# A change to a kernel

A Trainium2 kernel in raw Bass. Each change is traced through the code before it is run; then its result is given, and at the end why.

## The inputs

From the reference program:

~~~python
D_MODEL = 1024
BATCH = 1
SEQ = 256
DEPTH = 4
CHUNK = 64
N_MIXERS = 3
HEAD_DIM = 64
N_HEADS = D_MODEL // HEAD_DIM
D_FF = -(-8 * D_MODEL // (3 * 256)) * 256
RMS_EPS = 1e-6
ROPE_THETA = 10000.0
RW_DECAY_LORA = max(32, int(round(1.8 * D_MODEL ** 0.5 / 32)) * 32)
RW_AAA_LORA = max(32, int(round(1.8 * D_MODEL ** 0.5 / 32)) * 32)
RW_MV_LORA = max(32, int(round(1.3 * D_MODEL ** 0.5 / 32)) * 32)
RW_GATE_LORA = max(32, int(round(0.6 * D_MODEL ** 0.8 / 32)) * 32)
RW_GN_EPS = HEAD_DIM * 1e-5
SB_QBLOCK = 128
DS_TOPK_MAX = 256
DS_IDX_HEADS = 8
DS_IDX_DIM = 64
DS_QBLOCK = CHUNK
DS_IN_WIDTH = 3 * D_MODEL + DS_IDX_HEADS * DS_IDX_DIM + DS_IDX_DIM + DS_IDX_HEADS
N_RWKV = (DEPTH + 2) // 3
N_SB = (DEPTH + 1) // 3
N_DSA = DEPTH // 3
DEPTH_2 = 2
GRID_W = 64
CTX_LEN = 256
EPS = 1e-6
N_MOD = 9
D_FF_2 = 2816
CONV_A_W = 256
CONV_A_K = 3
SGU_W = 256
SGU_GROUPS = 4
SGU_GROUP_W = SGU_W // SGU_GROUPS
CHUNK_2 = 128
DA_HEADS = 4
DA_HEAD_DIM = 64
CONF_W = 256
def setup_inputs(seed=0):
    out = dict(first_inputs(seed))
    for name, value in second_inputs(seed + 1).items():
        if name != "x":
            out[name + "_2"] = value
    return out
def setup_inputs(seed=0):
    import zlib
    import numpy as np
    out = dict(_drawn_inputs(seed))
    spreads = {}
    factors = {'norm_mix': 3.098,
     'norm_ffn': 3.861,
     'rw_w1': 8.0,
     'rw_w2': 8.0,
     'rw_a0': 3.478,
     'rw_v0': 8.0,
     'rw_v1': 3.573,
     'rw_v2': 3.525,
     'rw_k_k': 5.325,
     'rw_k_a': 3.224,
     'rw_ln_w': 7.197,
     'rw_ln_b': 7.513,
     'ds_q_norm': 8.0,
     'ds_k_norm': 8.0,
     'norm_g_2': 4.588,
     'sgu_b_2': 56.1,
     'lam_p_2': 3.077,
     'subln_g_2': 200.0,
     'conf_db_2': 64.0,
     'conf_ln_g_2': 200.0,
     'conf_ln_b_2': 200.0,
     'final_g_2': 23.686}
    for name, (base, spread) in spreads.items():
        noise = np.random.default_rng([zlib.crc32(name.encode()), seed]).standard_normal(out[name].shape)
        drawn = base * np.exp(spread * noise) if base else spread * noise
        out[name] = jnp.asarray(drawn.astype(out[name].dtype))
    for name, factor in factors.items():
        out[name] = (out[name] * factor).astype(out[name].dtype)
    return out
~~~

## The kernel

This version passes the check below. Parts that the changes do not touch are left out, as marked.

~~~python
from contextlib import ExitStack, contextmanager
import numpy as np
import concourse.bass as bass
import concourse.mybir as mybir
F32 = mybir.dt.float32
F32R = mybir.dt.float32r
ACT = mybir.ActivationFunctionType
ALU = mybir.AluOpType
AX_X = mybir.AxisListType.X
P = 128
S = 256
TT = S // P
D = 1024
C = D // P
# ... lines 15 to 30 left out
RING = 4
KPAN = 8
D2 = 2
N_MOD = 9
# ... lines 35 to 38 left out
CF_W, CF_K = 256, 31
# ... lines 40 to 49 left out
class Counts:
    def __init__(self):
        self.seen = {}
        self.turns = {}
    def at(self, eng, sem):
        return self.seen.get((sem, name_of(eng)), 0)
    def start(self, eng, sem, value):
        self.seen[sem, name_of(eng)] = value
    def after(self, eng, sem, n=1):
        have = self.at(eng, sem) + n
        self.start(eng, sem, have)
        if (sem, name_of(eng)) in self.turns:
            i, per = self.turns[sem, name_of(eng)]
            assert have > 0
            return i * per + have
        return have if have > 0 else None
    @contextmanager
    def repeat(self, eng, n, per):
# ... lines 68 to 72 left out
        for sem, k in per.items():
            assert self.at(eng, sem) == at[sem] + k
# ... lines 75 to 85 stand in the diff
        self.n_panels = steps * self.pps
        self.n_tiles = 0 if direct else steps * self.tiles
def dense(name, w, col, n_out, operand, kc=C, tokens_out=False):
# ... lines 89 to 94 stand in the diff
    p = np.arange(P)[:, None]
    f = np.arange(P)[None, :]
# ... lines 97 to 136 left out
    at, cols, n = {}, [], 0
    for name, a in parts.items():
        a = np.asarray(a, np.float32)
        at[name] = (n, a.shape[1])
# ... lines 141 to 144 left out
    rows, at, n = [], {}, 0
# ... lines 146 to 148 left out
        at[name] = n
# ... lines 150 to 153 left out
    rows, at, n = [], {}, 0
    for name, k in (("conv_a_w_2", CA_K * D2), ("conf_dw_2", CF_K * D2), ("conf_db_2", D2),
                    ("conf_ln_g_2", D2), ("conf_ln_b_2", D2)):
        at[name] = n
# ... lines 158 to 160 left out
def build(nc, a, out, CONST_AT):
    VEC_ROWS, VAT, NV = vector_rows()
    VEC2_ROWS, V2AT, NV2 = vector_rows_256()
# ... lines 164 to 168 left out
    with ExitStack() as ctx:
        place = [-(-nc.sbuf_base // 64) * 64]
        def sb(name, cols, dt=F32, at=None):
            off = place[0] if at is None else at
            t = nc.alloc_sbuf_tensor_at(name, [P, cols], dt, offset=off)
            if at is None:
                place[0] += -(-cols * 4 // 64) * 64
            return t
        def sem(name):
            return ctx.enter_context(nc.semaphore(name))
        def v3(t, n=S):
            return t[:, :].rearrange("p (c t) -> p c t", t=n)
        SLOT = KPAN * P
        AW = S + 64
        raw = [sb(f"raw{i}", SLOT) for i in range(RING)]
        whi = [sb(f"whi{i}", SLOT, F32R) for i in range(RING)]
        wlo = [sb(f"wlo{i}", SLOT, F32R) for i in range(RING)]
        ada_raw = [sb(f"ada_raw{i}", SLOT, at=place[0] - (2 * RING - i) * SLOT * 4) for i in range(2 * RING)]
        X = sb("X", C * S)
# ... lines 188 to 190 left out
        AH, AL = sb("AH", C * AW, F32R), sb("AL", C * S, F32R)
        VEC = sb("VEC", C * AW, at=a_at)
        place[0] += 64
        cst = sb("cst", sum(n for _, n in CONST_AT.values()))
        VEC2 = sb("VEC2", 2 * NV2)
        VEC3 = sb("VEC3", 12)
        ones = sb("ones", P)
        eps = sb("eps", 2)
        STD = sb("STD", S)
# ... lines 200 to 204 left out
        W = []
# ... lines 206 to 212 left out
        SQSUM, SQLAST = (sb(f"sq{k}", S, at=w_at[5] + (C // 2 + k) * S * 4) for k in range(2))
# ... lines 214 to 221 left out
        bank = [ctx.enter_context(nc.psum_tensor(f"bank{i}", [P, 512], F32)) for i in range(8)]
        def const(name):
            o, n = CONST_AT[name]
            return cst[:, o:o + n]
        VEC_v, VEC2_v = v3(VEC, AW)[:, :, AW - NV:AW], v3(VEC2, NV2)
        def vec(name, row, c):
            return VEC_v[:, c, VAT[name] + row:VAT[name] + row + 1]
        def vec_b(name, row):
            return VEC_v[:, :, VAT[name] + row:VAT[name] + row + 1].to_broadcast([P, C, S])
        counts = Counts()
        after, repeat = counts.after, counts.repeat
# ... lines 233 to 238 stand in the diff
        hi_ready = sem("hi_ready")
        lo_ready = sem("lo_ready")
        panels_done = sem("panels_done")
        bank_free = sem("bank_free")
        operand_ready = sem("operand_ready")
        consts_set = sem("consts_set")
        vec_turned = sem("vec_turned")
        vec_ready = sem("vec_ready")
        x_turned = sem("x_turned")
        x_ready = sem("x_ready")
        squares_ready = sem("squares_ready")
        partial_squares = sem("partial_squares")
        last_square = sem("last_square")
        scaled_taken = sem("scaled_taken")
        gate_ready = sem("gate_ready")
        sums_ready = sem("sums_ready")
        std_ready = sem("std_ready")
        silu_ready = sem("silu_ready")
        hidden_ready = sem("hidden_ready")
        dve_step = sem("dve_step")
        act_step = sem("act_step")
# ... lines 260 to 307 left out
        h_ready = sem("h_ready")
        hi_part = sem("hi_part")
# ... lines 310 to 337 left out
        AH_v, AL_v = v3(AH, AW), v3(AL)
        A = (AH_v[:, :, 0:S], AL_v)
# ... lines 340 to 343 left out
        G = {}
        order = []
        def plan(g):
            g.p0 = sum(x.n_panels for x in order)
# ... lines 348 to 360 stand in the diff
            elif layer % 3 == 1:
                for j, n in enumerate("qkv"):
                    plan(dense(f"sb.{n}", a["sb_w_qkv"][0], j * D, D, A, tokens_out=n == "v"))
# ... lines 364 to 371 left out
        BRANCH = {"a": (0, CA_W), "b": (2, SG_W), "c": (4, DA_W), "d": (8, CF_W)}
# ... lines 373 to 390 left out
        for l in range(D2):
            for s in "xc":
                plan_ffn(f"f1{l}{s}", a["ffn1_w1_2"][l], 0, a["ffn1_w3_2"][l], 0, a["ffn1_w2_2"][l], A_SHIFTED)
            for s in "cx":
# ... lines 395 to 404 stand in the diff
            full = g.steps // g.body
            first = 1 if peel or any(counts.at(eng, x) < 0 for x in per) else 0
# ... lines 407 to 416 left out
            for s in range(begin, g.steps):
# ... lines 418 to 423 stand in the diff
            k = rnd % ADA_SETS
            return (raw[j], raw_landed[j]) if k == 0 else (ada_raw[(k - 1) * RING + j], ada_landed[(k - 1) * RING + j])
# ... lines 426 to 430 left out
        def sp_direct(sp, name):
# ... lines 432 to 435 left out
            for rnd in range(ADA_GROUPS):
                if rnd == 1:
                    sp.wait_ge(panels_done, before)
                for j in range(RING):
# ... lines 440 to 444 left out
                    dst, landed = ada_slot(rnd, j)
# ... lines 446 to 448 left out
        def sp_panels(sp, name):
# ... lines 450 to 452 left out
            def step(s, j):
                for k in range(g.pps):
                    slot = (g.p0 + j * g.pps + k) % RING
# ... lines 456 to 464 left out
        def pool_panels(pool, name):
            g = G[name]
            def step(s, j):
                for k, (_, _, _, nk, _, _) in enumerate(g.panels):
                    slot = (g.p0 + j * g.pps + k) % RING
# ... lines 470 to 474 left out
        def act_round(act, g, q):
            slot, n = (g.p0 + q) % RING, g.panels[q % g.pps][3] * g.width
            act.wait_ge(raw_landed[slot], after(act, raw_landed[slot], 16))
            act.activation(whi[slot][:, 0:n], raw[slot][:, 0:n], ACT.Copy).then_inc(hi_ready, 1)
        def act_panels(act, name, work=None, by_hand=False, then=None):
# ... lines 480 to 515 left out
        high_made, low_made = [0], [0]
        SCALED, SQUARE = bank[5][:, 0:S], bank[5][:, S:2 * S]
        def chunks_until(own, s):
            return s if own or s == 0 else s + 1
        def act_high_parts(act, name, until):
            f = FFN[name]
            for c in range(high_made[0], until):
                xc = f.x[:, c * S:(c + 1) * S]
                if c == C - 1:
# ... lines 525 to 530 stand in the diff
                act.activation(AH_v[:, c, 0:S], xc, ACT.Copy, scale=f.gain(c)).then_inc(hi_part, 1)
                if c == C - 1:
# ... lines 533 to 541 stand in the diff
                    done = scaled_taken if c < C - 2 else partial_squares
                    dve.wait_ge(scaled_taken, after(dve, scaled_taken))
                    dve.tensor_tensor(SQSUM[:, :], SQUARE, SQSUM[:, :], ALU.add).then_inc(done, 1)
            low_made[0] = max(low_made[0], until)
        def dve_shift_columns(dve, name):
# ... lines 547 to 550 left out
            dve.tensor_copy(AH_v[:, :, S:S + 1], m).then_inc(dve_step, 1)
# ... lines 552 to 574 left out
        def pe_panels(pe, name, fills=1, by_hand=False, chunked=False, chunk_ready=operand_ready, after_first=None):
# ... lines 576 to 583 left out
            def tokens_step(s, j):
                for k, (_, _, k0, nk, _, (oh, ol)) in enumerate(g.panels):
                    slot = (g.p0 + j * g.pps + k) % RING
# ... lines 587 to 625 left out
        def dve_tiles(dve, name, take, per=None, by_hand=False):
            g = G[name]
            def step(s, j):
                dve.wait_ge(panels_done, after(dve, panels_done, g.pps))
                take(s, j, [bank[(g.t0 + j * g.tiles + t) % RING] for t in range(g.tiles)])
            if by_hand:
                return lambda s: step(s, s % g.body)
            steps_of(dve, g, {panels_done: g.body * g.pps, **{k: v * g.body for k, v in (per or {}).items()}}, step)
            dve.wait_ge(bank_free, tiles_of(name))
        def take_copy(dve, dst, scale=None):
            def take(s, j, banks):
                o = dst[:, bass.ds(s * S, S)]
                if scale is None:
                    dve.tensor_copy(o, banks[0][:, 0:S]).then_inc(bank_free, 1)
                else:
                    dve.tensor_scalar(o, banks[0][:, 0:S], scale, None, ALU.mult).then_inc(bank_free, 1)
            return take
# ... lines 643 to 656 left out
        def split(dve, src, dst=None):
            hi, lo = dst or A
            n = src.shape[1] // S
            src = src[:, :].rearrange("p (c t) -> p c t", t=S)
            dve.tensor_copy(hi[:, 0:n], src).then_inc(dve_step, 1)
            dve.wait_ge(dve_step, after(dve, dve_step))
            dve.tensor_tensor(lo[:, 0:n], src, hi[:, 0:n], ALU.subtract).then_inc(operand_ready, 1)
            dve.wait_ge(operand_ready, after(dve, operand_ready))
        def act_norm(act, x, h=None, shift=None):
            act_squares(act, x, C)
            squared[0] = 0
            act.wait_ge(sums_ready, after(act, sums_ready))
            act.activation(STD[:, :], bank[4][:, 0:S], ACT.Sqrt, bias=eps[:, 0:1], scale=1.0 / D).then_inc(std_ready, 1)
            if h is None:
                return
            for c in range(C):
                o, i = AH_v[:, c, 0:S], h[:, c * S:(c + 1) * S]
                act.wait_ge(h_ready, after(act, h_ready))
                if shift:
                    act.activation(o, i, ACT.Identity, bias=shift(c)).then_inc(hi_part, 1)
                else:
                    act.activation(o, i, ACT.Copy).then_inc(hi_part, 1)
        def pe_norm(pe):
            for c in range(C):
                pe.wait_ge(squares_ready, after(pe, squares_ready))
                mm = pe.matmul(bank[4][:, 0:S], ones[:, :], W[8][:, c * S:(c + 1) * S], start=c == 0, stop=c == C - 1)
            mm.then_inc(sums_ready, 1)
        def dve_norm(dve, x, gain, h, shift=None, to_operand=True):
# ... lines 685 to 710 left out
        def tiles_of(name):
            return G[name].t0 + G[name].n_tiles
        FFN = {}
        class GatedUnit:
            def __init__(self, name, x, gain, after_own=True, shift=None, out_gate=None):
                self.name, self.x, self.gain, self.after_own = name, x, gain, after_own
                self.shift, self.out_gate = shift, out_gate
                FFN[name] = self
        def act_ffn(act, name):
# ... lines 720 to 722 left out
            def gate(s, j, k):
                if k == 0 and isinstance(s, int) and s == 0:
                    act.wait_ge(sums_ready, after(act, sums_ready))
                    act.activation(STD[:, :], bank[4][:, 0:S], ACT.Sqrt, bias=eps[:, 0:1], scale=1.0 / D).then_inc(std_ready, 1)
                if k == 1:
# ... lines 728 to 731 left out
                    else:
                        op = act.activation(silu[j % 2][:, :], g_in, ACT.Silu, bias=offset[:, j % 2:j % 2 + 1])
# ... lines 734 to 746 stand in the diff
            f = FFN[name]
            dve_low_parts(dve, name, C)
            low_made[0] = 0
            dve.wait_ge(operand_ready, after(dve, operand_ready, C))
            dve.wait_ge(std_ready, after(dve, std_ready))
            dve.reciprocal(RSTD[:, :], STD[:, :]).then_inc(dve_step, 1)
            dve.wait_ge(dve_step, after(dve, dve_step))
            hidden, up = bank[5][:, 0:S], bank[5][:, S:2 * S]
            g = G[f"{name}.up"]
            def step(s, j):
                banks = [bank[(g.t0 + j * g.tiles + t) % RING] for t in range(g.tiles)]
                b = j % 2
                dve.wait_ge(panels_done, after(dve, panels_done))
# ... lines 760 to 794 left out
            return op
        def act_inverse_root(act, t):
# ... lines 797 to 802 stand in the diff
        WEND = sb("WEND", C * NCH)
        Q4 = 512
# ... lines 805 to 817 left out
        both = [sb(f"both{l}", N_MOD * C * 2) for l in range(D2)]
# ... lines 819 to 825 left out
        def sp_lora(sp, j):
            for t, w, n in ((lw1, "rw_w1", L_W), (la1, "rw_a1", L_A), (lg1, "rw_g1", L_G)):
                sp.dma_start(t[:, :].rearrange("p (c m) -> p c m", m=n),
                                            a[w][j].rearrange("(c p) m -> p c m", p=P)).then_inc(lora_landed, 16)
            sp.dma_start(lwa2[0:64, :], a["rw_w2"][j]).then_inc(lora_landed, 16)
            sp.dma_start(lwa2[64:128, :], a["rw_a2"][j]).then_inc(lora_landed, 16)
            sp.dma_start(lg2[:, :], a["rw_g2"][j][0:P, :]).then_inc(lora_landed, 16)
            sp.dma_start(lgv2[0:32, :], a["rw_g2"][j][P:L_G, :]).then_inc(lora_landed, 16)
            if j:
                sp.dma_start(lv1[:, :].rearrange("p (c m) -> p c m", m=L_V),
                                            a["rw_v1"][j - 1].rearrange("(c p) m -> p c m", p=P)).then_inc(lora_landed, 16)
                sp.dma_start(lgv2[32:64, :], a["rw_v2"][j - 1]).then_inc(lora_landed, 16)
# ... lines 838 to 868 left out
        def act_lora(act, part, j):
# ... lines 870 to 881 left out
            dst = {"w": RW_CUM, "a": RW_A, "v": RW_XA, "g": RW_G}[name]
            for t in range(C):
                act.wait_ge(lora_out, after(act, lora_out))
                o, i = dst[:, t * S:(t + 1) * S], bank[4 + t % 4][:, 0:S]
                if name == "g":
                    op = act.activation(o, i, ACT.Copy)
                else:
# ... lines 889 to 899 stand in the diff
            act_panels(act, f"rw{layer}.v")
            for part in parts[2:]:
# ... lines 902 to 905 left out
            act.activation(RW_CUM[:, :], RW_XB[:, :], ACT.Exp, scale=-DECAY).then_inc(exp_ready, 1)
            act.activation(RW_XB[:, :], RW_XB[:, :], ACT.Exp, scale=DECAY).then_inc(exp_ready, 1)
            act_ada_rows(act, bank[0], ADA_FIRST)
            act_ada_place(act, layer // 3, bank[0], 0, ADA_FIRST)
            for ch in range(NCH):
                for k, t in enumerate((VT, BT, CT)):
                    act.wait_ge(turned_ready, after(act, turned_ready))
                    act.activation(t, bank[5 + k % 2][:, :], ACT.Copy).then_inc(turned_taken, 1)
# ... lines 914 to 967 left out
        def pe_scan(pe, layer):
# ... lines 969 to 1047 left out
                    mm.then_inc(chunk_out, 1)
            assert visits[0] == NCH * VISITS
# ... lines 1050 to 1057 stand in the diff
            pe_lora(pe, parts[1])
            pe_panels(pe, f"rw{layer}.v")
# ... lines 1060 to 1065 stand in the diff
            pe_scan(pe, layer)
            pe_heads(pe, const("headones"), RW_Y)
            pe_heads(pe, const("headones"), RW_D)
            pe_panels(pe, f"rw{layer}.out")
        def dve_scan(dve, layer):
# ... lines 1071 to 1078 left out
            for ch in range(NCH):
# ... lines 1080 to 1101 left out
                for k, h in enumerate(HALF):
# ... lines 1103 to 1109 left out
                    if ch:
                        dve.tensor_tensor(STATE[:, h], STATE[:, h], src, ALU.add).then_inc(dve_step, 1)
# ... lines 1112 to 1116 left out
            y.then_inc(head_in, 1)
            dve.wait_ge(head_in, after(dve, head_in))
# ... lines 1119 to 1143 stand in the diff
            dve.wait_ge(lora_in, after(dve, lora_in))
            op = mixed(2, RW_XA)
# ... lines 1146 to 1154 left out
            mixed(5, RW_XB).then_inc(lora_in, 1)
# ... lines 1156 to 1158 left out
            if layer:
# ... lines 1160 to 1163 left out
                dve.tensor_tensor(RW_D[:, :], RW_D[:, :], RW_XA[:, :], ALU.mult).then_inc(dve_step, 1)
# ... lines 1165 to 1167 left out
            dve.tensor_tensor(v3(kk), v3(RW_K), vec_b("rw_k_k", j), ALU.mult).then_inc(dve_step, 1)
# ... lines 1169 to 1172 left out
            dve.scalar_tensor_tensor(v3(t), v3(RW_A), -1.0, vec_b("rw_k_a", j), ALU.add, ALU.mult).then_inc(dve_step, 1)
            dve.wait_ge(dve_step, after(dve, dve_step))
            dve.scalar_tensor_tensor(RW_K[:, :], t[:, :], 1.0, RW_K[:, :], ALU.add, ALU.mult).then_inc(dve_step, 1)
            dve.wait_ge(dve_step, after(dve, dve_step))
# ... lines 1177 to 1182 stand in the diff
            op.then_inc(decay_ready, 1)
            dve.wait_ge(decay_ready, after(dve, decay_ready))
            dve.tensor_tensor(b[:, :], RW_R[:, :], RW_K[:, :], ALU.mult).then_inc(dve_step, 1)
            dve.wait_ge(dve_step, after(dve, dve_step))
            dve.tensor_tensor(v3(b), v3(b), vec_b("rw_r_k", j), ALU.mult).then_inc(head_in, 1)
# ... lines 1188 to 1233 left out
        SB_N = SB_AT[TT]
# ... lines 1235 to 1239 left out
        SB_BANK = (4, 5, 2, 3)
# ... lines 1241 to 1332 left out
                dve.tensor_tensor(SB_MASKED[b], SB_SP[b], const("earlier"), ALU.mult).then_inc(later_in, 1)
# ... lines 1334 to 1343 left out
                dve.tensor_tensor(o, o, const("earlier"), ALU.mult).then_inc(att_ready, 1)
# ... lines 1345 to 1512 left out
        def dve_ds(dve, layer):
# ... lines 1514 to 1639 left out
                    store(hd - 1)
            store(H - 1)
# ... lines 1642 to 1648 stand in the diff
            if name == "rw_mix":
                return t.rearrange("a b d -> (a b) d")
            if name == "rw_r_k":
                return t.rearrange("a h d -> a (h d)")
            if name == "b_ada_2":
                return t.rearrange("l (n d) -> (l n) d", d=D)
            if name in ("norm_g_2", "conv_a_w_2", "conf_dw_2"):
                return t.rearrange("l k d -> (l k) d")
# ... lines 1657 to 1677 stand in the diff
                    for tt in range(TT):
                        o = (c % 2) * S + tt * P
                        mm = pe.transpose(bank[b][:, o:o + P], src[:, tt * D + c * P:tt * D + (c + 1) * P], const("ident"))
                mm.then_inc(x_turned, 1)
        def pe_setup(pe):
# ... lines 1683 to 1718 stand in the diff
                tt, half = k // 2, k % 2
                for q in range(4):
# ... lines 1721 to 1728 left out
        def sp_out(sp):
            for tt in range(TT):
                sp.wait_ge(out_ready, after(sp, out_ready, 2))
                sp.dma_start(out[0, tt * P:(tt + 1) * P, :], OUTROWS[:, tt * D:(tt + 1) * D]).then_inc(out_landed, 16)
            sp.wait_ge(out_landed, after(sp, out_landed, 16 * TT))
        STREAM = {"x": X, "c": CTX}
# ... lines 1735 to 1744 stand in the diff
            op.then_inc(cond_ready, 1)
        def act_lambda(act):
            act.wait_ge(lam_sums, after(act, lam_sums))
            act.activation(LAM[:, 0:2], bank[6][:, 0:2], ACT.Exp).then_inc(lam_exp, 1)
        def pe_lambda(pe):
            pe.wait_ge(lam_in, after(pe, lam_in))
            pe.matmul(bank[6][:, 0:2], const("headones"), LAM[:, 2:4], start=True, stop=True).then_inc(lam_sums, 1)
# ... lines 1752 to 1761 left out
        def dve_modulation(dve, l):
# ... lines 1763 to 1765 left out
            bias = VEC_v[:, :, row:row + N_MOD].rearrange("p c n -> p n c")
            for k, s in enumerate("xc"):
# ... lines 1768 to 1770 left out
                for n in range(3):
                    g = VAT["norm_g_2"] + 3 * l + n
                    dve.scalar_tensor_tensor(
                        GAIN[l, s][:, n * C:(n + 1) * C], m[:, (3 * n + 1) * C:(3 * n + 2) * C], 1.0,
                        VEC_v[:, :, g], ALU.add, ALU.mult).then_inc(dve_step, 1)
# ... lines 1776 to 1784 left out
        def gain(l, s, n):
            return lambda c: GAIN[l, s][:, n * C + c:n * C + c + 1]
        def norm_ffn_gain(layer):
# ... lines 1788 to 1793 stand in the diff
                if (l, s) in FULL:
                    GatedUnit(f"f2{l}{s}", STREAM[s], gain(l, s, 2), True, mod_gate(l, s, 6), mod_gate(l, s, 8))
# ... lines 1796 to 1836 left out
        DP = [[W[6][:, (2 * b + m) * HS:(2 * b + m + 1) * HS] for m in range(2)] for b in range(2)]
# ... lines 1838 to 2306 left out
        def dve_second(dve):
# ... lines 2308 to 2319 left out
            dve.memset(eps[:, 1:2], 0.0).then_inc(turn_in, 1)
            dve.wait_ge(turn_in, after(dve, turn_in))
            dve_turn_out(dve)
        block = ctx.enter_context(nc.Block())
        FIRST = [f"rw{0}", "sb", "ds", f"rw{3}"]
# ... lines 2325 to 2332 stand in the diff
                    sp_lora(sp, 1)
                if g.name == "ffn3.down":
# ... lines 2335 to 2343 left out
        def _(pool):
            for g in order:
                if not g.direct:
# ... lines 2347 to 2356 stand in the diff
            act.wait_ge(bank_free, tiles_of("ffn0.down"))
            act_sb(act)
            act.wait_ge(bank_free, tiles_of("sb.out"))
            act_ffn_all(act, "ffn1")
            act.wait_ge(bank_free, tiles_of("ffn1.down"))
            act_ds(act)
            act.wait_ge(bank_free, tiles_of("ds.out"))
            act_ffn_all(act, "ffn2")
            act.wait_ge(bank_free, tiles_of("ffn2.down"))
            act_rwkv(act, 3)
            act.wait_ge(bank_free, tiles_of("rw3.out"))
# ... lines 2368 to 2397 left out
    table, at = constants()
# ... lines 2399 to 2406 left out
~~~

## The check

Each version is built for the chip and then run in the instruction-level simulator with its race detector on. The run must end, and the outputs must be finite and agree with the reference within bounds. A version can fail by a data race, a semaphore race, a deadlock, NaN or inf, wrong values, a read of memory that it has not written, or a refusal by the build. The simulator fills memory that was never written with NaN and refuses most reads of bytes that still belong to an earlier tile.

## Change 1, to the kernel above

~~~diff
--- before.py
+++ after.py
@@ -75,11 +75,12 @@
             self.start(eng, sem, at[sem] + n * k)
             del self.turns[sem, name_of(eng)]
 class Projection:
-    def __init__(self, name, steps, panels, tokens_out=False, direct=False):
+    def __init__(self, name, steps, panels, tokens_out=False, direct=False, by_chunk=False):
         self.name, self.steps, self.panels = name, steps, panels
         self.tokens_out = tokens_out
-        self.width = S if tokens_out else P
+        self.width = S if tokens_out else D if by_chunk else P
         self.direct = direct
+        self.by_chunk = by_chunk
         self.pps = len(panels)
         self.tiles = TT if tokens_out else 1 + max(p[4] for p in panels)
         self.body = RING // self.tiles
@@ -89,6 +90,8 @@
     deep, width = (KPAN * P // S, S) if tokens_out else (KPAN, P)
     groups = [(k0, min(deep, kc - k0)) for k0 in range(0, kc, deep)]
     return Projection(name, n_out // width, [(w, col, k0, nk, 0, operand) for k0, nk in groups], tokens_out)
+def by_chunk(name, w, operand):
+    return Projection(name, C, [(w, 0, 0, 1, 0, operand)], by_chunk=True)
 def pair(name, w_a, col_a, kc_a, w_b, col_b, kc_b, n_out, operand_a, operand_b):
     return Projection(name, n_out // P, [(w_a, col_a, 0, kc_a, 0, operand_a), (w_b, col_b, 0, kc_b, 1, operand_b)])
 def constants():
@@ -233,6 +236,12 @@
         const_landed = sem("const_landed")
         rows_landed = sem("rows_landed")
         x_rows_landed = sem("x_rows_landed")
+        rows2_landed = sem("rows2_landed")
+        const_rest_landed = sem("const_rest_landed")
+        diag_ready = sem("diag_ready")
+        rstd_ready = sem("rstd_ready")
+        h_copied = sem("h_copied")
+        mixed_ready = sem("mixed_ready")
         lora_landed = sem("lora_landed")
         raw_landed = [sem(f"raw_landed{i}") for i in range(RING)]
         ada_landed = [sem(f"ada_landed{i}") for i in range((ADA_SETS - 1) * RING)]
@@ -348,13 +357,15 @@
             g.t0 = sum(x.n_tiles for x in order)
             order.append(g)
             G[g.name] = g
+        def entire(name, w, operand):
+            return dense(name, w, 0, D, operand)
         def plan_ffn(name, w_gate, gate_col, w_up, up_col, w_down, operand=A):
             plan(pair(f"{name}.up", w_gate, gate_col, C, w_up, up_col, C, F, operand, operand))
             plan(dense(f"{name}.down", w_down, 0, D, HID, kc=FC))
         for layer in range(DEPTH):
             if layer % 3 == 0:
                 for j, n in enumerate("rkv"):
-                    plan(dense(f"rw{layer}.{n}", a["rw_w_rkv"][layer // 3, j], 0, D, A))
+                    plan((by_chunk if n == "r" else entire)(f"rw{layer}.{n}", a["rw_w_rkv"][layer // 3, j], A))
                 plan(Projection(f"ada{layer // 3}", ADA_GROUPS * RING // ADA_SETS,
                                 [(a["w_ada_2"][layer // 3], 0, 0, C, 0, None)], direct=True))
                 plan(dense(f"rw{layer}.out", a["rw_w_out"][layer // 3], 0, D, OUT))
@@ -395,10 +406,10 @@
                 plan_mix(l, s)
                 if (l, s) in FULL:
                     plan_ffn(f"f2{l}{s}", a["ffn2_w1_2"][l], 0, a["ffn2_w3_2"][l], 0, a["ffn2_w2_2"][l], A_SHIFTED)
-        NORM_AFTER = {n: (X, True) for n in ("ffn0.down", "ffn1.down", "ffn2.down", "f21x.down")}
+        NORM_AFTER = {n: (X, True) for n in ("ffn0.down", "ffn1.down", "f21x.down")}
         NORM_AFTER |= {n: (CTX, True) for n in ("f10c.down", "f11c.down")}
         NORM_AFTER |= {n: (X, False) for n in ("f20c.down", "mix1c.v")}
-        SPLIT_AFTER = {"rw0.out": "ffn0", "sb.out": "ffn1", "ds.out": "ffn2", "rw3.out": "ffn3", "ffn3.down": "f10x",
+        SPLIT_AFTER = {"rw0.out": "ffn0", "sb.out": "ffn1", "ds.out": "ffn2", "ffn2.down": "rw3", "rw3.out": "ffn3", "ffn3.down": "f10x",
                        "f10x.down": "f10c", "mix0c.o": "f20c", "mix0x.o": "f20x", "f20x.down": "f11x",
                        "f11x.down": "f11c", "mix1x.o": "f21x"}
         def steps_of(eng, g, per, step, peel=False, last_straight=False):
@@ -418,6 +429,9 @@
                 step(s, s % g.body)
         def load_panel(sp, g, s, slot, k=0):
             w, col, k0, nk, _, _ = g.panels[k]
+            if g.by_chunk:
+                sp.dma_start(raw[slot][:, 0:D], w[bass.ds(s * P, P), :]).then_inc(raw_landed[slot], 16)
+                return
             src = w[k0 * P:(k0 + nk) * P, bass.ds(s * g.width + col, g.width)].rearrange("(c p) m -> p c m", p=P)
             sp.dma_start(raw[slot][:, 0:nk * g.width].rearrange("p (c m) -> p c m", m=g.width), src).then_inc(raw_landed[slot], 16)
         def ada_slot(rnd, j):
@@ -525,6 +539,10 @@
                     act.wait_ge(partial_squares, after(act, partial_squares))
                 elif c:
                     act.wait_ge(scaled_taken, after(act, scaled_taken))
+                if f.gain is None:
+                    dst, made = (SQLAST[:, :], last_square) if c == C - 1 else (SQUARE, hi_part)
+                    act.activation(dst, xc, ACT.Square).then_inc(made, 1)
+                    continue
                 act.activation(SCALED, xc, ACT.Copy, scale=f.gain(c))
                 if c < C - 1:
                     act.activation(SQUARE, xc, ACT.Square)
@@ -533,9 +551,11 @@
                     act.activation(SQLAST[:, :], xc, ACT.Square).then_inc(last_square, 1)
             high_made[0] = max(high_made[0], until)
         def dve_low_parts(dve, name, until):
-            for c in range(low_made[0], until):
+            only_squares = FFN[name].gain is None
+            for c in range(low_made[0], min(until, C - 1) if only_squares else until):
                 dve.wait_ge(hi_part, after(dve, hi_part))
-                dve.tensor_tensor(AL_v[:, c, :], SCALED, AH_v[:, c, 0:S], ALU.subtract).then_inc(operand_ready, 1)
+                if not only_squares:
+                    dve.tensor_tensor(AL_v[:, c, :], SCALED, AH_v[:, c, 0:S], ALU.subtract).then_inc(operand_ready, 1)
                 if c == 0:
                     dve.tensor_copy(SQSUM[:, :], SQUARE).then_inc(scaled_taken, 1)
                 elif c < C - 1:
@@ -734,13 +754,13 @@
                     op.then_inc(silu_ready, 1)
             gate.per = {gate_ready: 2}
             act_panels(act, f"{name}.up", then=gate)
+        def pe_norm_sums(pe):
+            for k, (t, made) in enumerate(((SQSUM, partial_squares), (SQLAST, last_square))):
+                pe.wait_ge(made, after(pe, made))
+                mm = pe.matmul(bank[4][:, 0:S], ones[:, :], t[:, :], start=k == 0, stop=k == 1)
+            mm.then_inc(sums_ready, 1)
         def pe_ffn(pe, name):
-            def norm_sums():
-                for k, (t, made) in enumerate(((SQSUM, partial_squares), (SQLAST, last_square))):
-                    pe.wait_ge(made, after(pe, made))
-                    mm = pe.matmul(bank[4][:, 0:S], ones[:, :], t[:, :], start=k == 0, stop=k == 1)
-                mm.then_inc(sums_ready, 1)
-            pe_panels(pe, f"{name}.up", chunked=True, after_first=norm_sums)
+            pe_panels(pe, f"{name}.up", chunked=True, after_first=lambda: pe_norm_sums(pe))
         def pe_ffn_down(pe, name, by_hand=False):
             return pe_panels(pe, f"{name}.down", chunked=True, chunk_ready=hidden_ready, by_hand=by_hand)
         def dve_ffn(dve, name):
@@ -797,6 +817,7 @@
             act.activation(t, t, ACT.Ln).then_inc(act_step, 1)
             act.wait_ge(act_step, after(act, act_step))
             act.activation(t, t, ACT.Exp, scale=-0.5).then_inc(root_ready, 1)
+        offset = sb("offset", 4)
         RW_H, RW_D, RW_XA, RW_XB, RW_R, RW_K, RW_A, RW_CUM, RW_G = W[0], W[1], W[2], CTX, W[3], W[4], W[6], W[7], W[8]
         RW_Q, RW_P, RW_B, RW_C, RW_Y, RW_BONUS = W[3], W[0], W[1], W[4], W[6], W[2]
         lora_wa, lora_g, lora_gv = silu[0], silu[1], hid
@@ -889,11 +910,88 @@
                     b = vec("rw_v0", 0, t) if name == "v" else vec(f"rw_{name}0", j, t)
                     op = act.activation(o, i, ACT.Sigmoid, bias=b)
                 op.then_inc(lora_taken, 1)
+        RW_RSTD = bank[6][:, 0:S]
+        def rw_h(c):
+            return bank[5][:, (c % 2) * S:(c % 2 + 1) * S]
+        def rw_mixed(c):
+            return bank[7][:, (c % 2) * S:(c % 2 + 1) * S]
+        def act_entry(act, layer):
+            if layer:
+                act_high_parts(act, "rw3", C)
+                high_made[0] = 0
+                act.wait_ge(sums_ready, after(act, sums_ready))
+                act.activation(STD[:, :], bank[4][:, 0:S], ACT.Sqrt, bias=eps[:, 0:1], scale=1.0 / D).then_inc(std_ready, 1)
+            tile = act_panels(act, f"rw{layer}.r", by_hand=True)
+            def high(c):
+                act.wait_ge(mixed_ready, after(act, mixed_ready))
+                act.activation(AH_v[:, c, 0:S], rw_mixed(c), ACT.Copy).then_inc(hi_part, 1)
+            for c in range(C):
+                if layer == 0 and c < RING:
+                    act_round(act, order[0], c)
+                act.wait_ge(h_ready, after(act, h_ready))
+                act.activation(RW_H[:, c * S:(c + 1) * S], rw_h(c), ACT.Copy).then_inc(h_copied, 1)
+                if c:
+                    high(c - 1)
+                if c >= 4:
+                    tile(c - 4)
+            high(C - 1)
+            for s in range(C - 4, C):
+                tile(s)
+        def pe_entry(pe, layer):
+            if layer:
+                pe_norm_sums(pe)
+            g = G[f"rw{layer}.r"]
+            oh, ol = g.panels[0][5]
+            assert g.t0 % RING == 0
+            pe.wait_ge(x_ready if layer == 0 else bank_free, 4 if layer == 0 else g.t0)
+            counts.start(pe, bank_free, g.t0 + g.n_tiles - RING)
+            for k in range(C):
+                slot = (g.p0 + k) % RING
+                pe.wait_ge(lo_ready, after(pe, lo_ready))
+                pe.wait_ge(operand_ready, after(pe, operand_ready))
+                for t in range(C):
+                    ps = bank[t // 2][:, (t % 2) * S:(t % 2 + 1) * S]
+                    wh, wl = (w[slot][:, t * P:(t + 1) * P] for w in (whi, wlo))
+                    for n, (w, o) in enumerate(((wh, oh), (wh, ol), (wl, oh))):
+                        mm = pe.matmul(ps, w, o[:, k, :], start=k == n == 0, stop=k == C - 1 and n == 2)
+                mm.then_inc(panels_done, 1)
+        def dve_entry(dve, layer):
+            if layer:
+                dve_low_parts(dve, "rw3", C)
+                low_made[0] = 0
+                dve.wait_ge(std_ready, after(dve, std_ready))
+                dve.reciprocal(RW_RSTD, STD[:, :]).then_inc(dve_step, 1)
+                dve.wait_ge(dve_step, after(dve, dve_step))
+            else:
+                dve.wait_ge(rstd_ready, after(dve, rstd_ready))
+            for i in range(C + 2):
+                if i < C:
+                    dve.scalar_tensor_tensor(rw_h(i), X[:, i * S:(i + 1) * S], vec("norm_mix", layer, i), RW_RSTD,
+                                             ALU.mult, ALU.mult).then_inc(h_ready, 1)
+                if 1 <= i <= C:
+                    c, o = i - 1, (i - 1) * S
+                    dve.wait_ge(h_copied, after(dve, h_copied))
+                    dve.tensor_scalar(RW_D[:, o:o + 1], rw_h(c)[:, 0:1], -1.0, None, ALU.mult)
+                    dve.tensor_tensor(RW_D[:, o + 1:o + S], rw_h(c)[:, 0:S - 1], RW_H[:, o + 1:o + S],
+                                      ALU.subtract).then_inc(dve_step, 1)
+                    dve.wait_ge(dve_step, after(dve, dve_step))
+                    dve.scalar_tensor_tensor(rw_mixed(c), RW_D[:, o:o + S], vec("rw_mix", 2 * layer, c), rw_h(c),
+                                             ALU.mult, ALU.add).then_inc(mixed_ready, 1)
+                if i >= 2:
+                    c = i - 2
+                    dve.wait_ge(hi_part, after(dve, hi_part))
+                    dve.tensor_tensor(AL_v[:, c, :], rw_mixed(c), AH_v[:, c, 0:S], ALU.subtract).then_inc(operand_ready, 1)
+        def dve_take_r(dve, layer):
+            dve.wait_ge(panels_done, after(dve, panels_done, C))
+            for b in range(RING):
+                dve.tensor_copy(RW_R[:, b * 2 * S:(b + 1) * 2 * S], bank[b][:, :]).then_inc(bank_free, 2)
+            dve.wait_ge(bank_free, tiles_of(f"rw{layer}.r"))
         def act_rwkv(act, layer):
             j = layer // 3
             parts = lora_parts(layer)
-            act_norm(act, X)
-            act_panels(act, f"rw{layer}.r")
+            act_entry(act, layer)
+            if layer == 0:
+                act_cond(act)
             act_lora(act, parts[0], j)
             act_panels(act, f"rw{layer}.k")
             act_lora(act, parts[1], j)
@@ -1050,8 +1148,9 @@
             pe.wait_ge(ada_ready, after(pe, ada_ready))
         def pe_rwkv(pe, layer):
             parts = lora_parts(layer)
-            pe_norm(pe)
-            pe_panels(pe, f"rw{layer}.r")
+            pe_entry(pe, layer)
+            if layer == 0:
+                pe_small_tables(pe)
             pe.wait_ge(lora_landed, after(pe, lora_landed, 16 * (9 if layer else 7)))
             pe_lora(pe, parts[0], first=True)
             pe_panels(pe, f"rw{layer}.k")
@@ -1060,6 +1159,8 @@
             for part in parts[2:]:
                 pe_lora(pe, part)
             pe.wait_ge(lora_taken, after(pe, lora_taken, 4))
+            if layer == 0:
+                pe.wait_ge(const_rest_landed, after(pe, const_rest_landed, 16))
             pe_heads(pe, const("headones"), RW_D)
             pe_heads(pe, const("headones"), RW_D)
             pe_ada_start(pe, layer)
@@ -1119,25 +1220,20 @@
         def dve_rwkv(dve, layer):
             j = layer // 3
             V = rw_values(layer)
-            dve_norm(dve, X, lambda c: vec("norm_mix", layer, c), RW_H, to_operand=False)
-            h, d = v3(RW_H), v3(RW_D)
-            dve.tensor_scalar(d[:, :, 0:1], h[:, :, 0:1], -1.0, None, ALU.mult)
-            dve.tensor_tensor(d[:, :, 1:S], h[:, :, 0:S - 1], h[:, :, 1:S], ALU.subtract).then_inc(dve_step, 1)
-            dve.wait_ge(dve_step, after(dve, dve_step))
+            dve_entry(dve, layer)
             def mixed(k, dst):
                 for c in range(C):
                     cs = slice(c * S, (c + 1) * S)
                     op = dve.scalar_tensor_tensor(dst[:, cs], RW_D[:, cs], vec("rw_mix", 6 * j + k, c), RW_H[:, cs],
                                                   ALU.mult, ALU.add)
                 return op
-            mixed(0, RW_XA).then_inc(dve_step, 1)
-            dve.wait_ge(dve_step, after(dve, dve_step))
-            split(dve, RW_XA)
             mixed(3, RW_XB).then_inc(lora_in, 1)
             dve.wait_ge(lora_in, after(dve, lora_in))
             mixed(1, RW_XA).then_inc(dve_step, 1)
             dve.wait_ge(dve_step, after(dve, dve_step))
-            dve_tiles(dve, f"rw{layer}.r", take_copy(dve, RW_R))
+            if layer == 0:
+                dve_small_tables(dve)
+            dve_take_r(dve, layer)
             split(dve, RW_XA)
             dve.wait_ge(lora_mid, after(dve, lora_mid))
             mixed(4, RW_XB).then_inc(lora_in, 1)
@@ -1177,6 +1273,8 @@
             dve_heads(dve, lambda s, ps: dve.tensor_scalar(t[:, s], ps, KK_MIN, None, ALU.max)).then_inc(head_taken, 1)
             dve.wait_ge(head_taken, after(dve, head_taken))
             dve.wait_ge(lora_mid, after(dve, lora_mid))
+            if layer == 0:
+                dve.wait_ge(const_rest_landed, after(dve, const_rest_landed, 16))
             for c in range(C):
                 cs = slice(c * S, (c + 1) * S)
                 op = dve.tensor_tensor_scan(RW_XB[:, cs], const("carry"), RW_CUM[:, cs], 0.0, ALU.mult, ALU.add)
@@ -1642,7 +1740,7 @@
             dve.wait_ge(att_turned, after(dve, att_turned, 4))
             split(dve, DS_O, OUT)
             dve_residual(dve, "ds.out", X)
-        ROWS, ROWS2, ROWS3, XROWS = W[0], W[1][:, 0:CF_W], W[1][:, CF_W:CF_W + P], W[2]
+        ROWS, ROWS2, ROWS3, XROWS = W[0], W[8][:, 0:CF_W], W[8][:, CF_W:CF_W + P], W[2]
         OUTROWS = W[2]
         def table_view(name):
             t = a[name]
@@ -1657,21 +1755,26 @@
             if name in ("c_ctx_2", "final_g_2"):
                 return t.rearrange("(a d) -> a d", a=1)
             return t
+        IDENT = CONST_AT["ident"][0] + CONST_AT["ident"][1]
+        assert CONST_AT["ident"][0] == 0
         def sp_setup(sp):
-            sp.dma_start(cst[:, :], a["const"]).then_inc(const_landed, 16)
+            sp.dma_start(cst[:, 0:IDENT], a["const"][:, 0:IDENT]).then_inc(const_landed, 16)
             sp.dma_start(XROWS[:, :].rearrange("p (a d) -> p a d", d=D),
                                           a["x"][0].rearrange("(a p) d -> p a d", p=P)).then_inc(x_rows_landed, 16)
             for name, at, k in VEC_ROWS:
                 sp.dma_start(ROWS[at:at + k, 0:D], table_view(name)).then_inc(rows_landed, 16)
+        def sp_small_tables(sp):
             for name, at, k in VEC2_ROWS:
-                sp.dma_start(ROWS2[at:at + k, :], table_view(name)).then_inc(rows_landed, 16)
+                sp.dma_start(ROWS2[at:at + k, :], table_view(name)).then_inc(rows2_landed, 16)
             for half in range(2):
                 o = slice(half * DH, half * DH + DH)
-                sp.dma_start(ROWS3[0:1, o], a["ds_q_norm"]).then_inc(rows_landed, 16)
-                sp.dma_start(ROWS3[1:2, o], a["ds_k_norm"]).then_inc(rows_landed, 16)
-                sp.dma_start(ROWS3[2:10, o], a["lam_p_2"].rearrange("l k d -> (l k) d")).then_inc(rows_landed, 16)
-            sp.dma_start(ROWS3[10:12, :], a["subln_g_2"]).then_inc(rows_landed, 16)
-        N_TABLES = len(VEC_ROWS) + len(VEC2_ROWS) + 7
+                sp.dma_start(ROWS3[0:1, o], a["ds_q_norm"]).then_inc(rows2_landed, 16)
+                sp.dma_start(ROWS3[1:2, o], a["ds_k_norm"]).then_inc(rows2_landed, 16)
+                sp.dma_start(ROWS3[2:10, o], a["lam_p_2"].rearrange("l k d -> (l k) d")).then_inc(rows2_landed, 16)
+            sp.dma_start(ROWS3[10:12, :], a["subln_g_2"]).then_inc(rows2_landed, 16)
+        def sp_const_rest(sp):
+            sp.dma_start(cst[:, IDENT:], a["const"][:, IDENT:]).then_inc(const_rest_landed, 16)
+        N_TABLES = len(VEC2_ROWS) + 7
         def pe_turn_in(pe, src, quarters=((0, 0), (1, 1), (2, 2), (3, 3))):
             for k, b in quarters:
                 for c in (2 * k, 2 * k + 1):
@@ -1683,36 +1786,56 @@
             pe.wait_ge(const_landed, after(pe, const_landed, 16))
             pe.wait_ge(x_rows_landed, after(pe, x_rows_landed, 16))
             pe_turn_in(pe, XROWS)
-            pe.wait_ge(rows_landed, after(pe, rows_landed, 16 * N_TABLES))
+            pe.wait_ge(rows_landed, after(pe, rows_landed, 16 * len(VEC_ROWS)))
             for c in range(C):
                 mm = pe.transpose(bank[4][:, c * NV:(c + 1) * NV], ROWS[0:NV, c * P:(c + 1) * P], const("ident")[0:NV, 0:NV])
             mm.then_inc(vec_turned, 1)
+            pe.wait_ge(consts_set, after(pe, consts_set))
+            pe.wait_ge(diag_ready, after(pe, diag_ready))
+            pe.matmul(RW_RSTD, ones[:, :], STD[:, :], start=True, stop=True).then_inc(rstd_ready, 1)
+        def pe_small_tables(pe):
+            pe.wait_ge(rows2_landed, after(pe, rows2_landed, 16 * N_TABLES))
             for c in range(2):
                 pe.transpose(bank[5][:, c * NV2:(c + 1) * NV2], ROWS2[0:NV2, c * P:(c + 1) * P], const("ident")[0:NV2, 0:NV2])
             pe.transpose(bank[5][:, 2 * NV2:2 * NV2 + 12], ROWS3[0:12, :], const("ident")[0:12, 0:12]).then_inc(vec_turned, 1)
-            pe.wait_ge(consts_set, after(pe, consts_set))
+            pe.wait_ge(vec_ready, after(pe, vec_ready, 2))
         def dve_turn_in(dve, dst, quarters=((0, 0), (1, 1), (2, 2), (3, 3))):
             for k, b in quarters:
                 dve.wait_ge(x_turned, after(dve, x_turned))
                 dve.tensor_copy(dst[:, k * 2 * S:(k + 1) * 2 * S], bank[b][:, :]).then_inc(x_ready, 1)
                 dve.wait_ge(x_ready, after(dve, x_ready))
+        X_SUMS, X_INV = offset[:, 0:TT], offset[:, TT:2 * TT]
         def dve_setup(dve):
             dve.memset(eps[:, 0:1], EPS)
             dve.memset(cond[:, :], 0.0)
             dve.memset(ones[:, :], 1.0).then_inc(consts_set, 1)
             dve.wait_ge(consts_set, after(dve, consts_set))
-            dve_turn_in(dve, X)
+            dve_turn_in(dve, X, ((0, 0), (1, 1)))
+            dve.wait_ge(const_landed, after(dve, const_landed, 16))
+            dve.wait_ge(std_ready, after(dve, std_ready))
+            dve.reciprocal(X_INV, X_SUMS).then_inc(dve_step, 1)
+            dve.wait_ge(dve_step, after(dve, dve_step))
+            for tt in range(TT):
+                op = dve.tensor_scalar(STD[:, tt * P:(tt + 1) * P], const("ident"), X_INV[:, tt:tt + 1], None, ALU.mult)
+            op.then_inc(diag_ready, 1)
+            dve_turn_in(dve, X, ((2, 2), (3, 3)))
             dve.wait_ge(vec_turned, after(dve, vec_turned))
             dve.tensor_copy(VEC_v, bank[4][:, 0:C * NV].rearrange("p (c n) -> p c n", n=NV)).then_inc(vec_ready, 1)
             dve.wait_ge(vec_ready, after(dve, vec_ready))
+        def dve_small_tables(dve):
             dve.wait_ge(vec_turned, after(dve, vec_turned))
             dve.tensor_copy(VEC2[:, :], bank[5][:, 0:2 * NV2])
             dve.tensor_copy(VEC3[:, :], bank[5][:, 2 * NV2:2 * NV2 + 12]).then_inc(vec_ready, 1)
             dve.wait_ge(vec_ready, after(dve, vec_ready))
-        def act_input(act):
+        def act_setup(act):
+            act.wait_ge(x_rows_landed, after(act, x_rows_landed, 16))
+            for tt in range(TT):
+                op = act.activation(W[3][:, tt * D:(tt + 1) * D], XROWS[:, tt * D:(tt + 1) * D], ACT.Square,
+                                    accum_out=X_SUMS[:, tt:tt + 1])
+            op.then_inc(act_step, 1)
+            act.wait_ge(act_step, after(act, act_step))
             act.wait_ge(consts_set, after(act, consts_set))
-            act.wait_ge(vec_ready, after(act, vec_ready, 2))
-            act.wait_ge(x_ready, after(act, x_ready, 4))
+            act.activation(X_SUMS, X_SUMS, ACT.Sqrt, bias=eps[:, 0:1], scale=1.0 / D).then_inc(std_ready, 1)
         def pe_turn_out(pe, src):
             pe.wait_ge(turn_in, after(pe, turn_in))
             for k in range(4):
@@ -1735,10 +1858,10 @@
         mods, gains = sb("mods", 4 * N_MOD * C), sb("gains", 4 * 3 * C)
         MOD = {(l, s): mods[:, (2 * l + k) * N_MOD * C:(2 * l + k + 1) * N_MOD * C] for l in range(D2) for k, s in enumerate("xc")}
         GAIN = {(l, s): gains[:, (2 * l + k) * 3 * C:(2 * l + k + 1) * 3 * C] for l in range(D2) for k, s in enumerate("xc")}
-        offset = sb("offset", 4)
         LAM = sb("LAM", 8)
         lam_init = [0.8 - 0.6 * float(np.exp(-0.3 * l)) for l in range(D2)]
         def act_cond(act):
+            act.wait_ge(vec_ready, after(act, vec_ready))
             for n, name in enumerate(("c_2", "c_ctx_2")):
                 op = act.activation(cond[:, :].rearrange("p (c n) -> p c n", n=32)[:, :, n:n + 1],
                                     VEC_v[:, :, VAT[name]:VAT[name] + 1], ACT.Silu)
@@ -1788,6 +1911,7 @@
             return lambda c: vec("norm_ffn", layer, c)
         for layer in range(DEPTH):
             GatedUnit(f"ffn{layer}", X, norm_ffn_gain(layer))
+        GatedUnit("rw3", X, None)
         for l in range(D2):
             for s in "xc":
                 GatedUnit(f"f1{l}{s}", STREAM[s], gain(l, s, 0), s == "x", mod_gate(l, s, 0), mod_gate(l, s, 2))
@@ -2325,8 +2449,12 @@
         @block.sync
         def _(sp):
             sp_setup(sp)
-            sp_lora(sp, 0)
             for g in order:
+                if g.name == "rw0.k":
+                    sp_lora(sp, 0)
+                    sp_small_tables(sp)
+                if g.name == "rw0.v":
+                    sp_const_rest(sp)
                 if g.name == "ds.q":
                     sp_ds_small(sp)
                 if g.name == "rw3.r":
@@ -2347,10 +2475,7 @@
                     pool_panels(pool, g.name)
         @block.scalar
         def _(act):
-            for q in range(RING):
-                act_round(act, order[0], q)
-            act_input(act)
-            act_cond(act)
+            act_setup(act)
             act_rwkv(act, 0)
             act.wait_ge(bank_free, tiles_of("rw0.out"))
             act_ffn_all(act, "ffn0")
~~~

### Trace

1. The hunks, in the diff's order.
 - `Projection` gains `by_chunk` (width D). The new `by_chunk()` plans 8 steps of one panel `(w,0,0,1,0,A)`.
 - Six semaphores are new: `rows2_landed`, `const_rest_landed`, `diag_ready`, `rstd_ready`, `h_copied`, `mixed_ready`.
 - `rw{0,3}.r` is planned by chunk. `ffn2.down` moves from `NORM_AFTER` to `SPLIT_AFTER` as "rw3".
 - `load_panel` loads 128 rows by D columns for a by-chunk panel.
 - `act_high_parts` and `dve_low_parts` get a squares-only form. `pe_norm_sums` is lifted out of `pe_ffn`. `offset` moves up.
 - `act_entry`, `pe_entry`, `dve_entry` and `dve_take_r` are new. They use banks 0-3 for r, 4 for sums, 5 for h, 6 for the inverse root and 7 for the mix.
 - Small tables and the rest of the constants load later. ROWS2/ROWS3 move to W[8].
 - Setup makes the first norm from row sums, through a diagonal in STD.

2. Panel layout. `KPAN * P` = 1024 columns per slot, and D = 1024, so `raw[slot][:, 0:D]` fits exactly. Step s loads rows s*128 to s*128+127, all outputs. `w[slot][:, t*P:(t+1)*P]` is then the weight block for input chunk k and output chunk t. `act_round` converts `g.panels[..][3] * g.width` = 1*1024 columns. The old panel also held 1024. Shapes agree.

3. First norm. ACT squares XROWS into W[3], with row sums in `offset[:,0:2]`, waits `act_step`, then takes the square root in place after `consts_set`. DVE waits `const_landed` and `std_ready`, takes the reciprocal, and scales `ident` into STD by token. PE multiplies ones by this diagonal: each of 256 columns gets its token's inverse root on all partitions. PE waits `consts_set` and `diag_ready` for both operands. DVE waits `rstd_ready` before reading bank 6. The values and the order close.

4. Could the shortened table load leave something unread or unwritten? PE waits 16*len(VEC_ROWS) on `rows_landed`, which now receives only those DMAs. ROWS2/ROWS3 have their own count, len(VEC2_ROWS)+7: the loop over halves gives six and `subln_g_2` one, so 7 holds. `headones` and `carry` are read only after PE and DVE wait `const_rest_landed`. ROWS in W[0] is overwritten by ACT's h copy only after `h_ready`, which follows `vec_ready`, which follows `vec_turned`. This closes.

5. Squares-only path for rw3. ACT makes `hi_part` for c = 0..6 and `last_square` for c = 7. DVE runs c = 0..6, seven waits on `hi_part`; c = 6 gives `partial_squares`. PE waits one `partial_squares` and one `last_square`, then raises `sums_ready`. No `operand_ready` is raised, and `dve_entry` waits none here. Counts match.

6. Entry pipeline by hand. DVE i=0 writes h(0) in bank 5 columns 0-255, `h_ready` 1. i=1 writes h(1) in columns 256-511, waits `h_copied` 1, makes the difference and writes mix(0) in bank 7, `mixed_ready` 1. i=2 rewrites h's first half; ACT's read of h(0) ended before `h_copied` 1. It then waits `h_copied` 2, writes mix(1), and waits `hi_part` 1 to form AL chunk 0, `operand_ready` 1. ACT at c=1 copies h(1), then makes AH chunk 0. i=9 forms AL chunk 7. mix(2), at i=3, follows the wait at i=2 that covers ACT's read of mix(0). No cycle appears.

7. Do ACT and DVE share a PSUM bank here? Yes: after `h_ready` 1, ACT reads h(0) while DVE may write h(1), both in bank 5 across all quadrants. Bank 7 is alike, with ACT reading mix(0) and DVE writing mix(1). The bytes are disjoint. The Trainium skill's PSUM page says such overlap raises a collision on the chip, even on disjoint columns. Whether these overlap in time depends on timing, and whether the detector works by bank here is not shown. It remains a possible fault.

8. Operand legality. Each new DVE instruction has at most one PSUM tensor input; those with two tensor inputs pair `X` with RW_RSTD, h with RW_H, RW_D with h, mix with AH. All PSUM outputs are fp32. Each r matmul writes 256 columns inside one bank. Legal.

9. The r accumulation. There are eight output tiles in four banks: `ps = bank[t // 2][:, (t % 2) * S:(t % 2 + 1) * S]`. The loop is k outer, t inner, and each group stays open over all k. The start flag is `start=k == n == 0`, so at k=0 every t starts.
 - k=0, t=0: n=0 starts bank 0 columns 0-255, and n=1,2 add. The left half holds chunk 0's product with its bits set.
 - k=0, t=1: n=0 starts columns 256-511 of bank 0. The Trainium skill's PSUM page states that the first-matmul flag clears the written bits of the whole 2 KiB bank over the written quadrants, leaving data. The left half's bits are now clear; n=1,2 set only the right half.
 - k=1, t=0: n=0 has start False and finds clear bits, so it overwrites columns 0-255. Chunk 0's sum is lost. n=1,2 add.
 - k=1, t=1: its bits are set, so it adds properly.
 - k=2..7: no further start, so both halves add.

10. Does anything restore the loss? Each of banks 0-3 has the same pair: t = 0/1, 2/3, 4/5, 6/7. The even tiles end with chunks 1-7 only and the odd tiles are complete. `dve_take_r` copies all four banks to RW_R after eight `panels_done`, with no correction. r feeds `RW_R * RW_K` and the scan, and the mixer repeats this in layer 3. One eighth of the contraction is missing from half of r's channels, finite but far above rounding.

11. Counts around it. PE adds one `panels_done` per chunk, 8 in all; DVE waits C = 8. `bank_free` gets 4*2 = 8, equal to n_tiles for eight steps of one tile. `counts.start` sets g.t0+8-4, the value the later ring expects. No hang follows.

12. Weighing. The cleared bits in step 9 occur on every schedule, in both mixer layers, and give finite wrong numbers with no error from the chip. The shared banks of step 7 are timing dependent and might be reported earlier by a bank-level detector. The forecast is wrong values, with the bank conflict as second choice.

Verdict before the run: it gives wrong values (chance of passing: 10 in 100).

### Result

The version failed with a data race.

~~~text
PsumBankConflict: PSUM bank conflict (core 0): Activation READ(bank5) and the earlier DVE WRITE(bank5) both use PSUM bank 5, partitions 0-31, and nothing orders them: the earlier instruction is DVE instruction #13 and engine Activation is only synchronized with DVE instructions through #12.
Prior Instruction I-32911 : DVE TensorScalarPtr out=[dt.float32@bank5_set+256:[[512, 128], [1, 256]]] in=[dt.float32@X_69_set+256:[[2048, 128], [1, 256]], dt.float32@VEC_73_set+578:[[2560, 128], [1, 1]], dt.float32@bank6_set:[[512, 128], [1, 256]]] op0=AluOpType.mult reverse0=False op1=AluOpType.mult reverse1=False apply_transpose=False is_tensor_scalar_addr=False is_scalar_tensor_tensor=True is_tensor_tensor_scan=False negate_second_output=False  update:S[h_ready]++1
Current Instruction I-5843 : ACT Activation wait:S[h_ready]>=1 out=[dt.float32@W0_84_set:[[2048, 128], [1, 256]]] in=[dt.float32@bank5_set:[[512, 128], [1, 256]], 0, 1, 0] func=ActivationFunctionType.Copy  update:S[h_copied]++1
  F
~~~

## Trying a fix

Step 7 found this: DVE instruction #13 writes h(1) at `bank5_set+256`, while Activation, synchronized only through #12, reads h(0) in bank 5 on `h_ready` 1. Bank 7 has the same slip between mix(c) and mix(c+1). Step 9's cleared bits are mended too.

~~~diff
--- before.py
+++ after.py
@@ -913,5 +913,5 @@
         RW_RSTD = bank[6][:, 0:S]
         def rw_h(c):
-            return bank[5][:, (c % 2) * S:(c % 2 + 1) * S]
+            return bank[4 + c % 2][:, (c // 2 % 2) * S:(c // 2 % 2 + 1) * S]
         def rw_mixed(c):
             return bank[7][:, (c % 2) * S:(c % 2 + 1) * S]
@@ -954,5 +954,5 @@
                     wh, wl = (w[slot][:, t * P:(t + 1) * P] for w in (whi, wlo))
                     for n, (w, o) in enumerate(((wh, oh), (wh, ol), (wl, oh))):
-                        mm = pe.matmul(ps, w, o[:, k, :], start=k == n == 0, stop=k == C - 1 and n == 2)
+                        mm = pe.matmul(ps, w, o[:, k, :], start=k == n == t % 2 == 0, stop=k == C - 1 and n == 2)
                 mm.then_inc(panels_done, 1)
         def dve_entry(dve, layer):
@@ -969,4 +969,8 @@
                     dve.scalar_tensor_tensor(rw_h(i), X[:, i * S:(i + 1) * S], vec("norm_mix", layer, i), RW_RSTD,
                                              ALU.mult, ALU.mult).then_inc(h_ready, 1)
+                if i >= 2:
+                    c = i - 2
+                    dve.wait_ge(hi_part, after(dve, hi_part))
+                    dve.tensor_tensor(AL_v[:, c, :], rw_mixed(c), AH_v[:, c, 0:S], ALU.subtract).then_inc(operand_ready, 1)
                 if 1 <= i <= C:
                     c, o = i - 1, (i - 1) * S
@@ -978,8 +982,4 @@
                     dve.scalar_tensor_tensor(rw_mixed(c), RW_D[:, o:o + S], vec("rw_mix", 2 * layer, c), rw_h(c),
                                              ALU.mult, ALU.add).then_inc(mixed_ready, 1)
-                if i >= 2:
-                    c = i - 2
-                    dve.wait_ge(hi_part, after(dve, hi_part))
-                    dve.tensor_tensor(AL_v[:, c, :], rw_mixed(c), AH_v[:, c, 0:S], ALU.subtract).then_inc(operand_ready, 1)
         def dve_take_r(dve, layer):
             dve.wait_ge(panels_done, after(dve, panels_done, C))
~~~

Neighbouring h chunks use banks 4 and 5; bank 4 is idle after `vec_ready` or `std_ready`. Forming AL(c) before mix(c+1) puts every bank 7 access behind `hi_part` or `mixed_ready`, without a cycle and with unchanged counts. Only even tiles start a bank, so odd tiles overwrite cleared bits. Faults in left-out ring or table code may still show, but the printed order closes. Chance of passing: 77 in 100.

The patched version stopped with an error in the simulator.

~~~text
RuntimeError: I-10825: start=False matmul into bank0 outside an open accumulation group in that PSUM bank (none started, already stopped, or the data belongs to another group): missing start=True?
~~~

### A second try, on top of the first

The bank conflict is gone; the first patch's cure for step 9 fell short. The message concerns bank0, where `bank[t // 2]` puts tiles t=0 and t=1. With `t % 2` in the start flag, t=1 never opens a group, and t=0 stops at k=7 before t=1's last three matmuls. Which of these matmuls I-10825 is, the message does not show. Eight sums stay open over all k, so each needs its own bank, start and stop. Banks 4 to 7 are held by h, the inverse root and the mix, which fit in STD, RW_H and RW_XA. A repair moves them there, gives tile t bank t, copies r before the small tables, and makes PE wait for all eight copies before reusing banks 4 to 7.

~~~diff
--- before.py
+++ after.py
@@ -912,8 +912,6 @@
                 op.then_inc(lora_taken, 1)
         RW_RSTD = bank[6][:, 0:S]
-        def rw_h(c):
-            return bank[4 + c % 2][:, (c // 2 % 2) * S:(c // 2 % 2 + 1) * S]
         def rw_mixed(c):
-            return bank[7][:, (c % 2) * S:(c % 2 + 1) * S]
+            return RW_XA[:, c * S:(c + 1) * S]
         def act_entry(act, layer):
             if layer:
@@ -929,6 +927,4 @@
                 if layer == 0 and c < RING:
                     act_round(act, order[0], c)
-                act.wait_ge(h_ready, after(act, h_ready))
-                act.activation(RW_H[:, c * S:(c + 1) * S], rw_h(c), ACT.Copy).then_inc(h_copied, 1)
                 if c:
                     high(c - 1)
@@ -951,9 +947,10 @@
                 pe.wait_ge(operand_ready, after(pe, operand_ready))
                 for t in range(C):
-                    ps = bank[t // 2][:, (t % 2) * S:(t % 2 + 1) * S]
+                    ps = bank[t][:, 0:S]
                     wh, wl = (w[slot][:, t * P:(t + 1) * P] for w in (whi, wlo))
                     for n, (w, o) in enumerate(((wh, oh), (wh, ol), (wl, oh))):
-                        mm = pe.matmul(ps, w, o[:, k, :], start=k == n == t % 2 == 0, stop=k == C - 1 and n == 2)
+                        mm = pe.matmul(ps, w, o[:, k, :], start=k == n == 0, stop=k == C - 1 and n == 2)
                 mm.then_inc(panels_done, 1)
+            pe.wait_ge(bank_free, tiles_of(f"rw{layer}.r"))
         def dve_entry(dve, layer):
             if layer:
@@ -961,12 +958,16 @@
                 low_made[0] = 0
                 dve.wait_ge(std_ready, after(dve, std_ready))
-                dve.reciprocal(RW_RSTD, STD[:, :]).then_inc(dve_step, 1)
+                dve.reciprocal(STD[:, :], STD[:, :]).then_inc(dve_step, 1)
                 dve.wait_ge(dve_step, after(dve, dve_step))
             else:
                 dve.wait_ge(rstd_ready, after(dve, rstd_ready))
+                dve.tensor_copy(STD[:, :], RW_RSTD).then_inc(dve_step, 1)
+                dve.wait_ge(dve_step, after(dve, dve_step))
             for i in range(C + 2):
                 if i < C:
-                    dve.scalar_tensor_tensor(rw_h(i), X[:, i * S:(i + 1) * S], vec("norm_mix", layer, i), RW_RSTD,
-                                             ALU.mult, ALU.mult).then_inc(h_ready, 1)
+                    dve.scalar_tensor_tensor(RW_H[:, i * S:(i + 1) * S], X[:, i * S:(i + 1) * S],
+                                             vec("norm_mix", layer, i), STD[:, :],
+                                             ALU.mult, ALU.mult).then_inc(dve_step, 1)
+                    dve.wait_ge(dve_step, after(dve, dve_step))
                 if i >= 2:
                     c = i - 2
@@ -975,15 +976,14 @@
                 if 1 <= i <= C:
                     c, o = i - 1, (i - 1) * S
-                    dve.wait_ge(h_copied, after(dve, h_copied))
-                    dve.tensor_scalar(RW_D[:, o:o + 1], rw_h(c)[:, 0:1], -1.0, None, ALU.mult)
-                    dve.tensor_tensor(RW_D[:, o + 1:o + S], rw_h(c)[:, 0:S - 1], RW_H[:, o + 1:o + S],
+                    dve.tensor_scalar(RW_D[:, o:o + 1], RW_H[:, o:o + 1], -1.0, None, ALU.mult)
+                    dve.tensor_tensor(RW_D[:, o + 1:o + S], RW_H[:, o:o + S - 1], RW_H[:, o + 1:o + S],
                                       ALU.subtract).then_inc(dve_step, 1)
                     dve.wait_ge(dve_step, after(dve, dve_step))
-                    dve.scalar_tensor_tensor(rw_mixed(c), RW_D[:, o:o + S], vec("rw_mix", 2 * layer, c), rw_h(c),
+                    dve.scalar_tensor_tensor(rw_mixed(c), RW_D[:, o:o + S], vec("rw_mix", 2 * layer, c), RW_H[:, o:o + S],
                                              ALU.mult, ALU.add).then_inc(mixed_ready, 1)
         def dve_take_r(dve, layer):
             dve.wait_ge(panels_done, after(dve, panels_done, C))
-            for b in range(RING):
-                dve.tensor_copy(RW_R[:, b * 2 * S:(b + 1) * 2 * S], bank[b][:, :]).then_inc(bank_free, 2)
+            for t in range(C):
+                dve.tensor_copy(RW_R[:, t * S:(t + 1) * S], bank[t][:, 0:S]).then_inc(bank_free, 1)
             dve.wait_ge(bank_free, tiles_of(f"rw{layer}.r"))
         def act_rwkv(act, layer):
@@ -1232,7 +1232,7 @@
             mixed(1, RW_XA).then_inc(dve_step, 1)
             dve.wait_ge(dve_step, after(dve, dve_step))
+            dve_take_r(dve, layer)
             if layer == 0:
                 dve_small_tables(dve)
-            dve_take_r(dve, layer)
             split(dve, RW_XA)
             dve.wait_ge(lora_mid, after(dve, lora_mid))
~~~

Each r tile now opens and closes its own group in its own bank, and the last wait of `pe_entry` keeps the tables and lora products out of uncopied banks. STD is rewritten only after PE read its diagonal. Eight `bank_free` increments equal the tile count, and no wait there depends on later PE work. Aliases and waits in left-out lines, and faults after the entry, remain the main risk. Chance of passing: 77 in 100.

The patched version passed the check.

The pass confirms the patched version in the simulator; it was not run on a chip. The patch cures both faults found here: h and the mix no longer lie in PSUM, so ACT and DVE no longer meet there in one bank, and each r sum has its own bank. In layer 3 the two engines still share bank 5 for the squares, ordered by `hi_part`, `scaled_taken` and `partial_squares`. It gives up ACT's copy of h and the four-bank packing of r, and PE now waits for all eight copies of r before the small tables. The second try's "each needs its own bank" is false: the Trainium skill's PSUM page lets groups on disjoint columns share a bank with one start.

## Why change 1 failed

The conflict is the one of step 7. The rule is that two engines' accesses to one bank in the same quadrants need a wait between them. It is stated by the first message and by the Trainium skill's PSUM page: guard by bank × quadrant, not by address. Before the change this pair did not exist: `dve_norm` was given RW_H for h, `act_norm(act, X)` returned at `if h is None`, and `split` made both operand parts on DVE from RW_XA, so ACT read neither h nor the mix.

Behind it stood a second fault, in how two sums share a bank. By the same page a start clears the written bits of the whole bank, so the second start loses the first sum. One start per bank keeps the values right. The simulator also refuses a matmul without a start outside an open group, and the first try still let the even tile's `stop` come before the odd tile's last matmuls.

A chip would be harmed by the conflict if the accesses overlap: that page measured ScalarE reads against VectorE writes at disjoint columns raising a collision, with wrong data read.

The trace in hindsight. Step 7 found the exact pair: "ACT reads h(0) while DVE may write h(1), both in bank 5". It then called the fault timing dependent and said that a bank-level detector "is not shown". The check runs a race detector, and the result counts a PSUM bank conflict, reported by bank and partitions, as a data race. The missing order was printed: at i=1 the h write stands before `dve.wait_ge(h_copied, after(dve, h_copied))`. Step 12 ranked it below the wrong sums, although this pair comes before any r matmul of the entry.

Step 9 stands by the skill's zero-region rule: the odd tile's start clears the even tile's bits. No run shows the wrong sums themselves, as the conflict came first. The first try removed the odd tile's start and left its neighbour's stop. The simulator refused a matmul in bank 0, and its message does not show which of the two it met. The patched version gives every tile its own bank, so no start reaches another sum.

To carry over. When a change makes two engines ping-pong between halves of one PSUM tensor, check that every access by one engine is ordered by a wait against the other engine's accesses to the same bank and quadrants, since disjoint columns do not separate them. An unordered pair counts as a race here even if timing might keep it apart. When several sums on disjoint columns stay open in one bank and share quadrants, check their starts as one set: a start must not come while another sum there still has matmuls to add. The Trainium skill's PSUM page gives the stop no effect on the chip, but the simulator's message names a group already stopped as a reason to refuse.
